# A change to a kernel

A Trainium2 kernel in Tile. Each change is traced through the code before it is run; then its result is given, and at the end why.

## The inputs

From the reference program:

~~~python
D_MODEL = 1024
BATCH = 1
SEQ = 1024
DEPTH = 1
GRID_W = 64
CTX_LEN = 256
D_MIX = D_MODEL
N_GROUPS = 4
D_GROUP = D_MIX // N_GROUPS
CONV_WIDTH = 31
FNET_HEADS = 4
FNET_HEAD_DIM = D_GROUP // FNET_HEADS
NA_HEADS = 4
NA_HEAD_DIM = D_GROUP // NA_HEADS
NA_WIN_ROWS = 8
NA_WIN_COLS = 16
NA_QBLOCK_COLS = 16
NA_KBLOCK_COLS = NA_QBLOCK_COLS + NA_WIN_COLS
SSM_GROUP_CH = 16
SSM_GROUPS = D_GROUP // SSM_GROUP_CH
SSM_STATE = 64
D_FF = 4 * D_MODEL
EPS = 1e-6
COLS_CONV = 2 * D_GROUP
COLS_FNET = D_GROUP
COLS_NA = 3 * D_GROUP
COLS_SSM = D_GROUP
IN_COLS = COLS_CONV + COLS_FNET + COLS_NA + COLS_SSM
kernel_name = "hybrid_parallel_group_dit_block"
_first_inputs = setup_inputs
_narrow_inputs = setup_inputs
~~~

The reference program's inputs, by name, type and shape:

~~~text
x: float32 [1, 1024, 1024]
c: float32 [1, 1024]
ctx: float32 [1, 256, 1024]
c_ctx: float32 [1024]
w_mod: float32 [1, 1024, 6144]
b_mod: float32 [1, 6144]
g_norm_mix: float32 [1, 1024]
w_in: float32 [1, 1024, 1792]
conv_w_dw: float32 [1, 31, 256]
conv_b_dw: float32 [1, 256]
conv_ln_g: float32 [1, 256]
conv_ln_b: float32 [1, 256]
conv_w_pw: float32 [1, 256, 256]
conv_b_pw: float32 [1, 256]
fnet_w: float32 [1, 256, 256]
fnet_b: float32 [1, 256]
na_rpb: float32 [1, 4, 15, 31]
ssm_a_re: float32 [1, 2, 16, 64]
ssm_a_im: float32 [1, 2, 16, 64]
ssm_log_dt: float32 [1, 2, 16]
ssm_b_re: float32 [1, 2, 16, 64, 16]
ssm_b_im: float32 [1, 2, 16, 64, 16]
ssm_c_re: float32 [1, 2, 16, 16, 64]
ssm_c_im: float32 [1, 2, 16, 16, 64]
ssm_d: float32 [1, 256]
ssm_w_glu: float32 [1, 256, 512]
ssm_b_glu: float32 [1, 512]
g_group: float32 [1, 1024]
w_out: float32 [1, 1024, 1024]
b_out: float32 [1, 1024]
g_norm_mlp: float32 [1, 1024]
w_ff1: float32 [1, 1024, 4096]
b_ff1: float32 [1, 4096]
w_ff2: float32 [1, 4096, 1024]
b_ff2: float32 [1, 1024]
g_final: float32 [1024]
~~~

## The kernel

This version passes the check below. Parts that the changes do not touch are left out, as marked.

~~~python
from contextlib import ExitStack
import numpy as np
import concourse.bass as bass
import concourse.tile as tile
from concourse import mybir
F32 = mybir.dt.float32
F32R = mybir.dt.float32r
I32 = mybir.dt.int32
AF = mybir.ActivationFunctionType
ALU = mybir.AluOpType
AX = mybir.AxisListType
PSUM = bass.MemoryType.PSUM
DRAM = bass.MemoryType.DRAM
P = 128
T = 1024
H = 512
TC = 256
EPS = 1e-6
MAGIC = 12582912.0
TWO_PI = 6.2831845
PI_ = 3.14159225
NQ = 190
COLS = {}
# ... lines 24 to 30 left out
NCOLS = _n
CST = {}
# ... lines 33 to 37 left out
NCST = _n
def ap(t, off, pat):
    return bass.AP(tensor=t.tensor, offset=t.offset + off, ap=[list(p) for p in pat])
def body(tc, A, out, dbg=None):
    nc = tc.nc
    V, S, G, PE, SP = nc.vector, nc.scalar, nc.gpsimd, nc.tensor, nc.sync
    dbg = dbg or {}
    es = ExitStack()
    def open_pool(name, side=None, space=None, stack=None):
        kw = dict(name=name, bufs=1)
        if space is not None:
            kw["space"] = space
        if side is not None:
            kw["side"] = side
        if space is not DRAM:
            kw["reuse_waits"] = "tile"
        return (stack or es).enter_context(tc.tile_pool(**kw))
    def tap(name, src):
        if name in dbg:
            SP.dma_start(dbg[name], src)
    const = open_pool("const", "left")
    wts = open_pool("wts", "left")
    gv = open_pool("gv", "left")
# ... lines 61 to 64 left out
    def psum_phase(**tags):
        if cur:
            cur["stack"].close()
        cur["stack"] = ExitStack()
        cur["pool"] = open_pool("psum", space=PSUM, stack=cur["stack"])
        cur["tags"] = tags
    def ps_tile(tag, name, n=512):
        return cur["pool"].tile([P, n], F32, name=name, tag=tag, bufs=cur["tags"][tag])
    def mm_tile(name="mm"):
        return ps_tile("mm", name)
    def at_tile(name="at"):
        return ps_tile("at", name)
    psum_phase(mm=2, at=4, gv=1, gn=1)
    cols = const.tile([P, NCOLS], F32, name="cols")
    SP.dma_start(cols, A["cols"])
    cst = const.tile([P, NCST], F32, name="cst")
    SP.dma_start(cst, A["cst"])
    def C(name, i=0, n=1):
        o, w = COLS[name]
        return cols[:, o + i:o + i + n]
    def K(name):
        o, w = CST[name]
        return cst[:, o:o + w]
    ident = K("ident")
    ones = const.tile([P, P], F32, name="ones")
    V.memset(ones, 1.0)
    inv256 = const.tile([P, P], F32, name="inv256")
    V.memset(inv256, 1.0 / 256)
    invc = const.tile([P, 2], F32, name="invc")
    V.memset(invc[:, 0:1], 1.0 / 1024)
    V.memset(invc[:, 1:2], 1.0 / 256)
    epsc = const.tile([P, 1], F32, name="epsc")
    V.memset(epsc, EPS)
    mod = const.tile([P, 6, 8, 2], F32, name="mod")
    gsc = const.tile([P, 8, 2], F32, name="gsc")
    gsc2 = const.tile([P, 8], F32, name="gsc2")
    gb2 = const.tile([P, 8], F32, name="gb2")
    sT = const.tile([P, 8, 32], F32, name="sT")
    V.memset(sT, 0.0)
    cc = C("cc", 0, 16)
    cth = const.tile([P, 16], F32, name="cth")
    S.activation(cth, cc, AF.Tanh, scale=0.5)
    V.scalar_tensor_tensor(sT[:, :, 0:2], cth.rearrange("p (k v) -> p k v", v=2), 1.0,
                           cc.rearrange("p (k v) -> p k v", v=2), ALU.add, ALU.mult)
    def gemv(pool, wm, n, place, pt=None):
        pg = (pt or at_tile)("pg")
# ... lines 111 to 114 left out
        rows = pool.tile([P, n], F32, name="gv_rows", tag="gv_rows", bufs=2)
        S.copy(rows, pg[:, :n])
        pc = (pt or at_tile)("pc")
# ... lines 118 to 121 left out
    def set_mod(t, k, src):
        V.tensor_scalar(mod[:, t, k, :src.shape[-1]], src, 0.5, C("b_mod", t * 8 + k), ALU.mult, ALU.add)
    def rstd_col(pool, pt, acc, n, wi):
        nb = n // P
        pa = pt("pa")
        for b in range(nb):
            PE.matmul(pa[:, b:b + 1], acc[:, b * P:(b + 1) * P], invc[:, wi:wi + 1], start=True, stop=True)
        sd = pool.tile([P, 4], F32, name="sd", tag="sd", bufs=2)
        S.activation(sd[:, :nb], pa[:, :nb], AF.Sqrt, bias=epsc)
        rc = pool.tile([P, 4], F32, name="rc", tag="rc", bufs=2)
        V.reciprocal(rc[:, :nb], sd[:, :nb])
        return rc
    def rstd_row(pt, rc, n):
        pb = pt("pb")
        for b in range(n // P):
            PE.matmul(pb[:, b * P:(b + 1) * P], rc[:, b:b + 1].to_broadcast([P, P]), ident, start=True, stop=True)
        return pb
    def rstd_bc(pool, acc, n, wi, pt):
        return rstd_row(pt, rstd_col(pool, pt, acc, n, wi), n)
    def sumsq(pool, xs, n, eng=V):
        acc = pool.tile([P, n], F32, name="acc", tag="sqa", bufs=2)
        for k in range(8):
            if k == 0:
                S.activation(acc, xs[k], AF.Square)
            else:
                sq = pool.tile([P, n], F32, name="sq", tag="nt", bufs=3)
                S.activation(sq, xs[k], AF.Square)
                eng.tensor_tensor(acc, acc, sq, ALU.add)
        return acc
    def normchunk(pool, x, n, g, sh, pb, name, tag, hpool):
        t = pool.tile([P, n], F32, name="nt", tag="nt", bufs=3)
        V.scalar_tensor_tensor(t, x, g, pb[:, :n], ALU.mult, ALU.mult)
        nb = 32 if tag == "h" else 16
        hi = hpool.tile([P, n], F32R, name=name + "h", tag=tag, bufs=nb)
        S.activation(hi, t, AF.Identity, bias=sh)
        lo = hpool.tile([P, n], F32R, name=name + "l", tag=tag, bufs=nb)
        V.scalar_tensor_tensor(lo, t, sh, hi.bitcast(F32), ALU.add, ALU.subtract)
        return hi, lo
    def modnorm(pool, acc, xs, n, gcol, scol, name, tag, hpool):
        pb = rstd_bc(pool, acc, n, 0, at_tile)
        hl_ = [normchunk(pool, xs[k], n, gcol(k), scol(k), pb, name, tag, hpool) for k in range(8)]
        return [x[0] for x in hl_], [x[1] for x in hl_]
    def load_w(src, lo_eng=None, name="w"):
        raw = wts.tile([P, 8, P], F32, name="wraw", tag="wraw", bufs=3)
        SP.dma_start(raw, src)
        hi = wts.tile([P, 8, P], F32R, name="whi", tag="whi", bufs=3)
        S.activation(hi, raw, AF.Copy)
        lo = wts.tile([P, 8, P], F32R, name="wlo", tag="wlo", bufs=3)
        (lo_eng or G).tensor_tensor(lo, raw, hi.bitcast(F32), ALU.subtract)
        return hi, lo
    def mm3(o, pairs):
        n = len(pairs)
        for i, (sh, sl, mh, ml) in enumerate(pairs):
            PE.matmul(o, sh, mh, start=i == 0, stop=False)
            PE.matmul(o, sh, ml, start=False, stop=False)
            PE.matmul(o, sl, mh, start=False, stop=i == n - 1)
    def split(dst_hi, dst_lo, src, lo_eng=None):
        S.activation(dst_hi, src, AF.Copy)
        (lo_eng or G).tensor_tensor(dst_lo, src, dst_hi.bitcast(F32), ALU.subtract)
    def group_norm_d(pool, g, src, dst):
        sq = [pool.tile([P, H], F32, name="gsq", tag="gsq", bufs=2) for _ in range(2)]
        for m in range(2):
            S.activation(sq[m], src[m], AF.Square)
        V.tensor_tensor(sq[0], sq[0], sq[1], ALU.add)
        rs = rstd_bc(pool, sq[0], H, 1, lambda name: ps_tile("gn", name))
        for m in range(2):
            V.scalar_tensor_tensor(src[m], src[m], C("g_group", 2 * g + m), rs, ALU.mult, ALU.mult)
            SP.dma_start(dst[m], src[m])
    qk_d = dram.tile([512, T], F32, name="qk_d")
    kc_d = dram.tile([256, TC], F32, name="kc_d")
    v_d = dram.tile([T, 256], F32, name="v_d")
    vc_d = dram.tile([TC, 256], F32, name="vc_d")
    u_d = dram.tile([2, P, T], F32, name="u_d")
    us_d = dram.tile([256, 8, 160], F32, name="us_d")
    kb = dram.tile([16, 16, 15, 16], F32, name="kb")
    ys_d = dram.tile([256, 8, P], F32, name="ys_d")
    yg_d = dram.tile([2, 2, P, T], F32, name="yg_d")
# ... lines 199 to 201 left out
    def load_x(hf):
        x = [p1.tile([P, 2, H], F32, name="x", tag="x", bufs=8) for _ in range(4)]
        for q in range(4):
            SP.dma_start(x[q], A["xT"][:, 2 * q:2 * q + 2, hf * H:(hf + 1) * H])
        xt.append([x[k // 2][:, k % 2, :] for k in range(8)])
    hh, hl = [[], []], [[], []]
    def norm_x(hf, pb, k):
        a_, b_ = normchunk(p1, xt[hf][k], H, gsc[:, k, 0:1], mod[:, 0, k, 0:1], pb, "x", "h", hp)
        hh[hf].append(a_)
        hl[hf].append(b_)
    pbs = []
    for hf in range(2):
        load_x(hf)
        pbs.append(rstd_bc(p1, sumsq(p1, xt[hf], H, (V, G)[hf]), H, 0, at_tile))
    FIRST = (12, 13, 8)
    cw = {}
    def load_wm(k):
        r = [p1.tile([P, 4, 256], F32, name="wm", tag="wm", bufs=3),
             wts.tile([P, 4, 256], F32, name="wm", tag="wraw", bufs=3)]
        for q in range(2):
            SP.dma_start(r[q], A["wmodA"][k][:, 4 * q:4 * q + 4, :])
        return lambda k_: r[k_ // 4][:, k_ % 4, :]
    for k in range(8):
        gemv(p1, load_wm(k), 256, lambda b, src, k=k: set_mod(b, k, src))
        V.tensor_scalar(gsc[:, k, :], mod[:, 1, k, :], 1.0, C("g_mix", k), ALU.add, ALU.mult)
        if k < 3:
            cw[FIRST[k]] = load_w(A["w_in"][FIRST[k]], V)
        for hf in range(2):
            norm_x(hf, pbs[hf], k)
    st.close()
    cts = ExitStack()
    xp = open_pool("ctxp", "left", stack=cts)
    mod_state = [0, None]
    gvp = ps_tile("gv", "gvp")
    def mods(n):
        for _ in range(n):
            i, rows = mod_state
            if i < 32:
                wm = wts.tile([P, 8, P], F32, name="wmB", tag="wraw", bufs=3)
                SP.dma_start(wm, A["wmodB"][i])
                pg = gvp[:, i % 2 * P:i % 2 * P + P]
                for k in range(8):
                    q = k % 4
                    PE.matmul(pg[32 * q:32 * q + 32, :], sT[:, k, :], wm[:, k, :], start=k < 4, stop=k >= 4,
                              skip_group_check=True)
            if rows is not None:
                t, k = divmod(i - 1, 8)
                c0 = 2 * P + 2 * (i - 1)
                PE.matmul(gvp[:, c0:c0 + 2], rows, K("sel"), start=True, stop=True, skip_group_check=True)
                if k == 7:
                    V.scalar_tensor_tensor(mod[:, 2 + t], gvp[:, c0 - 14:c0 + 2].rearrange("p (k v) -> p k v", v=2), 0.5,
                                           C("b_mod", (2 + t) * 8, 8)[:, :, None].to_broadcast([P, 8, 2]),
                                           ALU.mult, ALU.add)
            mod_state[1] = None
            if i < 32:
                mod_state[0], mod_state[1] = i + 1, gv.tile([P, P], F32, name="gv_rows", tag="gv_rows", bufs=2)
                S.copy(mod_state[1], pg)
    def x_steps(w, hf, done, tag="mm"):
        o = ps_tile(tag, "mm")
        for k in range(8):
            for i, (a_, b_) in enumerate(((w[0], hh), (w[0], hl), (w[1], hh))):
                PE.matmul(o, a_[:, k, :], b_[hf][k], start=k == 0 and i == 0, stop=k == 7 and i == 2)
                yield
        done(o)
    def x_tile(w, hf, tag="mm"):
        r = []
        for _ in x_steps(w, hf, r.append, tag):
            pass
        return r[0]
    def e2_tile(name):
        return xp.tile([P, H], F32, name=name, tag="e2", bufs=4)
    def ev_ssm(m, hf, o):
        t = e2_tile("pS").rearrange("p (j c) -> p j c", j=8)
        S.copy(t[:, ::-1, :], o.rearrange("p (c j) -> p j c", j=8))
        S.dma_start(us_d[m * P:(m + 1) * P, :, 32 + hf * 64:96 + hf * 64], t)
    def ev_k(ti, hf, o):
        t = e2_tile("kt")
        S.copy(t, o)
        S.dma_start(qk_d[(ti - 6) * P:(ti - 5) * P, hf * H:(hf + 1) * H], t)
    def ev_q(ti, hf, o):
        t = e2_tile("qt")
        S.copy(t.rearrange("p (j r c) -> p j r c", j=4, c=16), o.rearrange("p (r j c) -> p j r c", j=4, c=16))
        S.dma_start(qk_d[(ti - 6) * P:(ti - 5) * P, hf * H:(hf + 1) * H], t)
    def ev_u(ti, hf, o):
        t = e2_tile("ut")
        S.copy(t, o)
        S.dma_start(u_d[ti - 4, :, hf * H:(hf + 1) * H], t)
    ctt = []
    for k in range(8):
        ctt.append(xp.tile([P, TC], F32, name="ctt", tag="hc", bufs=16))
        SP.dma_start(ctt[k], A["ctxT"][:, k, :])
    for hf in range(2):
        for ti in FIRST:
            o = x_tile(cw[ti], hf, "gn" if ti == 8 else "mm")
            if ti >= 12:
                ev_ssm(ti - 12, hf, o)
            else:
                ev_k(ti, hf, o)
            if hf == 1:
                mods(2)
    ch, cl = modnorm(xp, sumsq(xp, ctt, TC), ctt, TC,
                     lambda k: gsc[:, k, 1:2], lambda k: mod[:, 0, k, 1:2], "c", "hc", xp)
    def c_tile(w):
        o = mm_tile()
        mm3(o[:, :TC], [(w[0][:, k, :], w[1][:, k, :], ch[k], cl[k]) for k in range(8)])
        return o
    for m in range(2):
        o = c_tile(cw[12 + m])
        pC = xp.tile([P, 8, 32], F32, name="pC", tag="pC", bufs=1)
        S.copy(pC[:, ::-1, :], o[:, :TC].rearrange("p (c j) -> p j c", j=8))
        S.dma_start(us_d[m * P:(m + 1) * P, :, 0:32], pC)
    def k_ctx(ti):
        o = c_tile(cw[ti])
        kc = xp.tile([P, TC], F32, name="kc", tag="pC", bufs=1)
        S.copy(kc, o[:, :TC])
        S.dma_start(kc_d[(ti - 8) * P:(ti - 7) * P, :], kc)
# ... lines 318 to 322 left out
    def tn(name, pool=None):
        return (pool or tp).tile([P, 16], F32, name="t_" + name)
    E_ = G
# ... lines 326 to 328 left out
    def expparts(x, pre):
# ... lines 330 to 339 left out
        ni = tp.tile([P, 16], I32, name="t_" + pre + "i")
# ... lines 341 to 343 left out
    def tt(o, a, b, op, eng=None):
        (eng or E_).tensor_tensor(o, a, b, op)
        return o
    are, aim = C("are", 0, 16), C("aim", 0, 16)
# ... lines 348 to 356 left out
    def frac(x):
        E_.tensor_scalar(kk, x, MAGIC, MAGIC, ALU.add, ALU.subtract)
        tt(x, x, kk, ALU.subtract)
# ... lines 360 to 366 left out
    S.activation(sn, tau, AF.Sin, scale=TWO_PI)
    S.activation(s2, tau, AF.Sin, scale=PI_)
    tt(cm, s2, s2, ALU.mult)
    E_.tensor_scalar(cm, cm, -2.0, 1.0, ALU.mult, ALU.mult)
    pw_r = tp.tile([P, 10, 16], F32, name="pw_r")
    pw_i = tp.tile([P, 10, 16], F32, name="pw_i")
# ... lines 373 to 393 left out
    def cmul(orr, oi, ar_, ai_, br_, bi_, shape, tg, eng, neg_i=False):
        def tmp_():
            if shape is None:
                return sp.tile([P, 2, 160], F32, name="cm", tag="ss", bufs=4).rearrange(
                    "p a b -> p (a b)")[:, :256].rearrange("p (a b) -> p a b", a=16)
            return tp.tile(shape, F32, name="cm", tag=tg, bufs=2)
# ... lines 400 to 409 left out
    def powstep(lo, n, base):
        bc = lambda t: t[:, base, None, :].to_broadcast([P, n, 16])
        cmul(pw_r[:, lo:lo + n, :], pw_i[:, lo:lo + n, :], bc(pw_r), bc(pw_i),
             pw_r[:, lo - base:lo - base + n, :], pw_i[:, lo - base:lo - base + n, :], [P, n, 16], f"pt{n}", E_)
# ... lines 414 to 417 left out
    pa_r = sp.tile([P, 10, 16], F32, name="pa_r")
    pa_i = sp.tile([P, 10, 16], F32, name="pa_i")
    pb_r = sp.tile([P, 8, 16], F32, name="pb_r")
    pb_i = sp.tile([P, 8, 16], F32, name="pb_i")
# ... lines 422 to 436 left out
    bn = [sp.tile([P, 2, 160], F32, name="bn", tag="ss", bufs=4).rearrange("p a b -> p (a b)")[:, :256]
          for _ in range(2)]
    cn = sp.tile([P, 2, 256], F32, name="cn")
# ... lines 440 to 444 left out
    bb_r = sp.tile([P, 16, 16], F32, name="bb_r")
    bb_i = sp.tile([P, 16, 16], F32, name="bb_i")
    cmul(bb_r, bb_i, bc16(zr), bc16(zi), b3(bn[0]), b3(bn[1]), None, "ss", G)
    tst.close()
    bm = sp.tile([P, 2, 16, 32], F32, name="bm")
# ... lines 450 to 452 left out
    GB = 2
    NB_ = 16 // GB
# ... lines 455 to 457 left out
    def tmp(name, w, tag):
        return sp2.tile([P, GB, w], F32, name=name, tag=tag, bufs=2)
    def tms(name, w):
        return sp.tile([P, GB, w], F32, name=name, tag="ss", bufs=4)
    cx_ = sp.tile([P, 2, GB, 240], F32, name="cx_")
    G.memset(cx_, 0.0)
    def ssm_setup(b):
# ... lines 465 to 476 left out
        ca = sp.tile([P, 2, GB, 160], F32, name="ca", tag="ca", bufs=3)
# ... lines 478 to 494 left out
        kt_ = sp.tile([32 * GB, 240], F32, name="kt_", tag="kt_", bufs=2)
# ... lines 496 to 498 left out
        tz = sp.tile([P, GB, P], F32, name="tz", tag="tz", bufs=3)
# ... lines 500 to 503 left out
        wt = sp.tile([P, GB, 2, P], F32, name="wt", tag="wt", bufs=3)
# ... lines 505 to 510 left out
    def ssm_tables(b):
        g0 = GB * b
        ph, p2 = [sp2.tile([P, GB, NQ], F32, name=n, tag=n, bufs=1) for n in ("ph", "p2")]
# ... lines 514 to 522 left out
        snt = sp2.tile([P, GB, NQ], F32, name="snt", tag="sn", bufs=2)
        cst_ = sp2.tile([P, GB, NQ], F32, name="cst_", tag="cs_", bufs=2)
        S.activation(fl(snt), fl(ph), AF.Sin, scale=-TWO_PI)
        S.activation(fl(p2), fl(ph), AF.Sin, scale=PI_)
# ... lines 527 to 529 left out
    def ssm_main(b, ca, tz, wt, snt, cst_):
        g0 = GB * b
        U = sp2.tile([P, GB, 192], F32, name="U", tag="U", bufs=2)
# ... lines 533 to 535 left out
        Ss = sp2.tile([P, 2, GB, NQ], F32, name="Ss", tag="Ss", bufs=2)
# ... lines 537 to 565 left out
        py = at_tile("py")
# ... lines 567 to 584 left out
    for hf in range(2):
# ... lines 586 to 588 left out
    for ti in (4, 5):
        w = load_w(A["w_in"][ti])
        for hf in range(2):
            ev_u(ti, hf, x_tile(w, hf))
            mods(1)
    wv = []
    for q in range(2):
        wv.append(load_w(A["w_v"][q]))
    wv = [[t.rearrange("p a b -> p (a b)").rearrange("p (k c) -> p k c", c=256) for t in w] for w in wv]
    for tb in range(10):
        o = mm_tile()
        pairs = []
        for k in range(8):
            if tb < 8:
                hf, b = divmod(tb, 4)
                a_, b_ = hh[hf][k][:, b * P:(b + 1) * P], hl[hf][k][:, b * P:(b + 1) * P]
            else:
                b = tb - 8
                a_, b_ = ch[k][:, b * P:(b + 1) * P], cl[k][:, b * P:(b + 1) * P]
            pairs.append((a_, b_, wv[k // 4][0][:, k % 4, :], wv[k // 4][1][:, k % 4, :]))
        mm3(o[:, :256], pairs)
        vt = xp.tile([P, 256], F32, name="vt", tag="vt", bufs=1)
        S.copy(vt, o[:, :256])
        if tb < 8:
            S.dma_start(v_d[tb * P:(tb + 1) * P, :], vt)
        else:
            S.dma_start(vc_d[(tb - 8) * P:(tb - 7) * P, :], vt)
    for ti in (6, 7):
        w = load_w(A["w_in"][ti])
        for hf in range(2):
            ev_q(ti, hf, x_tile(w, hf))
            mods(1)
    tap("qk", qk_d)
    tap("v", v_d)
    cts.close()
    cs = ExitStack()
    cp = open_pool("conv", "left", stack=cs)
    vs = []
    for m in range(2):
        v = cp.tile([P, T + 30], F32, name=f"cv{m}")
        V.memset(v[:, 0:15], 0.0)
        V.memset(v[:, T + 15:T + 30], 0.0)
        vs.append(v)
    wdw = cp.tile([P, 62], F32, name="wdw")
    V.tensor_scalar(wdw, C("w_dw", 0, 62), 0.5, None, ALU.mult)
    def conv_in(m):
        w = load_w(A["w_in"][2 + m])
        gth = [cp.tile([P, H], F32, name="cth", tag="csq", bufs=2) for _ in range(2)]
        for hf in range(2):
            S.activation(gth[hf], x_tile(w, hf), AF.Tanh, scale=0.5)
        w = load_w(A["w_in"][m])
        for hf in range(2):
            V.scalar_tensor_tensor(vs[m][:, 15 + hf * H:15 + (hf + 1) * H], gth[hf], 1.0, x_tile(w, hf),
                                   ALU.add, ALU.mult)
    sh = open_pool("shared", "left", stack=cs)
    ka = open_pool("keys", "left", stack=cs)
    gl = ExitStack()
    gp = open_pool("glu", "left", stack=gl)
    q4 = lambda name, dt=F32: sh.tile([P, T], dt, name=name, tag="q4", bufs=9)
    fwr = gp.tile([P, 2, 256], F32, name="fwr", tag="gsq", bufs=2)
    SP.dma_start(fwr, A["w_fnet"])
    fwh = gp.tile([P, 2, 256], F32R, name="fwh")
    fwl = gp.tile([P, 2, 256], F32R, name="fwl")
    split(fwh, fwl, fwr)
    zz = q4("zz")
    altr, z5 = zz[0:1, 0:257], zz[0:1, 512:768]
    SP.dma_start(altr, A["alt"])
    ut = [q4("fu") for _ in range(2)]
    for m in range(2):
        SP.dma_start(ut[m], u_d[m])
    dft = []
    for i in range(2):
        dft.append(q4("dft").rearrange("p (a b) -> p a b", a=4))
        SP.dma_start(dft[i], A["dft"][:, 4 * i:4 * i + 4, :])
    ue, uo = [], []
    for m in range(2):
        t = q4("eo")
        ue.append(t[:, 0:H])
        uo.append(t[:, H:T])
        V.tensor_copy(ue[m][:, 0:1], ut[m][:, 0:1])
        V.memset(uo[m][:, 0:1], 0.0)
# ... lines 670 to 675 left out
    Z = []
# ... lines 677 to 707 left out
    for m in range(2):
        pp, pq = ws[m]
        ws[m] = w = q4("ab")
        S.copy(w[:, 0:H], pp)
        S.copy(w[:, H:T], pq)
    for m in range(2):
        w = ws[m]
        a_, b_ = gp.tile([P, H], F32, name="fa", tag="gsq", bufs=2), gp.tile([P, H], F32, name="fb", tag="gsq", bufs=2)
        V.tensor_tensor(a_[:, 0:256], w[:, 0:256], w[:, 256:512], ALU.add)
        V.tensor_tensor(a_[:, 256:512], w[:, 0:256], w[:, 256:512], ALU.subtract)
        G.tensor_tensor(b_[:, 0:256], w[:, 512:768], w[:, 768:1024], ALU.add)
        V.tensor_tensor(b_[:, 256:512], w[:, 512:768], w[:, 768:1024], ALU.subtract)
        f = q4("ff")
        V.tensor_copy(f[:, 0:1], a_[:, 0:1])
        V.tensor_tensor(f[:, 1:256], a_[:, 1:256], b_[:, 0:255], ALU.subtract)
        V.tensor_copy(f[:, 256:257], b_[:, 511:512])
        V.tensor_tensor(f[:, 511:256:-1], a_[:, 257:512], b_[:, 256:511], ALU.add)
        V.tensor_copy(f[:, 512:513], a_[:, 256:257])
        G.tensor_tensor(f[:, 513:768], a_[:, 257:512], b_[:, 256:511], ALU.subtract)
        V.tensor_copy(f[:, 768:769], b_[:, 255:256])
        V.tensor_tensor(f[:, T - 1:768:-1], a_[:, 1:256], b_[:, 0:255], ALU.add)
        if m == 0:
            tap("f0", f)
        fh.append(q4("fh", F32R))
        fl_.append(q4("fl_", F32R))
        split(fh[m], fl_[m], f)
    norms = []
    for hf in range(2):
        sl = slice(hf * H, (hf + 1) * H)
        yf = q4("yf").rearrange("p (m c) -> p m c", m=2)
        for m in range(2):
            ms = slice(m * P, (m + 1) * P)
            o = at_tile("fo")
            mm3(o, [(fwh[:, k, ms], fwl[:, k, ms], fh[k][:, sl], fl_[k][:, sl]) for k in range(2)])
            S.activation(yf[:, m, :], o, AF.Identity, bias=C("b_fnet", m))
        if "y_f0" in dbg:
            SP.dma_start(dbg["y_f0"][:, sl], yf[:, 0, :])
        norms.append((1, [yf[:, m, :] for m in range(2)], [yg_d[0, m, :, sl] for m in range(2)]))
    for a_ in norms:
        group_norm_d(gp, *a_)
    h2 = lambda t: t.rearrange("p (m c) -> p m c", m=2)
    gr = h2(q4("gr"))
    SP.dma_start(gr, A["w_glu"])
    gh, glo = h2(q4("gh", F32R)), h2(q4("glo", F32R))
    split(gh, glo, gr)
    bg = gp.tile([P, 4], F32, name="bg")
    V.tensor_scalar(bg, C("b_glu", 0, 4), 0.5, None, ALU.mult)
    yv = ap(ys_d, 0, [[T, P], [P * T, 2], [1, T]])
    for hf in range(2):
        sl = slice(hf * H, (hf + 1) * H)
        ysb = h2(q4("ysb"))
        SP.dma_start(ysb, yv[:, :, sl])
        yh, yl = h2(q4("yh", F32R)), h2(q4("yl", F32R))
        split(yh, yl, ysb, V)
        ths = []
        for m in range(2):
            og, oa = at_tile("og"), at_tile("oa")
            for o, c in ((og, 2 + m), (oa, m)):
                cs_ = slice(c * P, (c + 1) * P)
                mm3(o, [(gh[:, k, cs_], glo[:, k, cs_], yh[:, k], yl[:, k]) for k in range(2)])
            th = gp.tile([P, H], F32, name="gth", tag="gth", bufs=4)
            S.activation(th, og, AF.Tanh, scale=0.5, bias=bg[:, 2 + m:3 + m])
            a1 = gp.tile([P, H], F32, name="ga", tag="gsq", bufs=2)
            S.activation(a1, oa, AF.Identity, scale=0.5, bias=bg[:, m:m + 1])
            V.scalar_tensor_tensor(th, th, 1.0, a1, ALU.add, ALU.mult)
            ths.append(th)
            if "y_sm" in dbg:
                for i in range(4):
                    SP.dma_start(dbg["y_sm"][m, :, 4 * hf + i:T:8], th[:, i * P:(i + 1) * P])
        norms.append((3, ths, [yg_d[1, m, :, sl] for m in range(2)]))
    for a_ in norms[2:]:
        group_norm_d(gp, *a_)
    vcx = ka.tile([P, 2, 256], F32, name="vcx")
    SP.dma_start(vcx, ap(vc_d, 0, [[256, P], [P * 256, 2], [1, 256]]))
    bts = []
    for jc in range(3):
        bts.append(ka.tile([P, 1024], F32, name=f"bt{jc}"))
        G.memset(bts[jc][:, 384:640], 0.0)
    JC, C0 = (0, 1, 1, 2), (0, 8, 24, 32)
    NU = 32
    heads, windows, state = {}, {}, {}
    unit = lambda n: (n // 16, n // 4 % 4, n % 4)
    def prep_bias(q):
        if q < 8:
            rh, hd = q // 4, q % 4
            windows[q] = ka.tile([P, 12, 48], F32, name="wt_", tag="wt_", bufs=2)
            SP.dma_start(windows[q], A["rpb"][hd, :, 4 - 4 * rh:16 - 4 * rh, :])
    def prep_head(q):
        rh, hd = q // 4, q % 4
        kr, kh, kl, qq = q4("kr"), q4("kh", F32R), q4("kl", F32R), q4("qq", F32R)
        qs, qr = qq[:, :H], qq[:, H:].bitcast(F32)
        for z in range(2):
            zs = slice(64 * z, 64 * z + 64)
            SP.dma_start(kr[zs, 0:768], qk_d[256 + hd * 64:256 + hd * 64 + 64, 256 * rh:256 * rh + 768])
            SP.dma_start(kr[zs, 768:T], kc_d[hd * 64:hd * 64 + 64, :])
            SP.dma_start(qr[zs, :], qk_d[hd * 64:hd * 64 + 64, rh * H:(rh + 1) * H])
        split(kh, kl, kr, V)
        S.activation(qs, qr, AF.Copy, scale=-0.125)
        V.scalar_tensor_tensor(qs[64:128], qr[64:128], -0.125, qs[64:128].bitcast(F32), ALU.mult, ALU.subtract)
        heads[q] = kh, kl, qs
    def prep_values(p, j):
        rh, pr = divmod(p, 2)
        vw = ka.tile([P, 3, P], F32, name="vw", tag="vw", bufs=4)
        for r in range(4):
            SP.dma_start(vw[32 * r:32 * r + 32],
                         ap(v_d, (rh * 256 + r * 64 + C0[j]) * 256 + pr * P, [[256, 32], [4 * 64 * 256, 3], [1, P]]))
        state["vw", p, j] = vw
    def bias(n):
        rh, hd, j = unit(n)
        jc, side = JC[j], hd % 2
        t = bts[jc][:, 640 * side:640 * side + 384].rearrange("p (r c) -> p r c", c=32)
        b0 = (16, 8, 0)[jc]
        G.tensor_tensor(t, K("colm")[:, None, jc * 32:(jc + 1) * 32].to_broadcast([P, 12, 32]),
                        windows[n // 4][:, :, b0:b0 + 32], ALU.subtract)
        G.tensor_tensor(t, t, K("rowm")[:, rh * 12:rh * 12 + 12, None].to_broadcast([P, 12, 32]), ALU.add)
# ... lines 823 to 833 left out
    NP_TAPS = 7
    accs = [None, None]
    def tap_steps(m, hf):
        if hf == 0:
            accs[m] = cp.tile([P, T], F32, name="cacc", tag="c4", bufs=2)
        o_ = hf * H
        acc = accs[m][:, o_:o_ + H]
        w = lambda k: wdw[:, m * 31 + k:m * 31 + k + 1]
        x = lambda k: vs[m][:, o_ + k:o_ + k + H]
        pacc = cp.tile([P, H], F32, name="pacc", tag="csq", bufs=2)
        S.activation(pacc, x(0), AF.Copy, scale=w(0))
        V.tensor_scalar(acc, x(NP_TAPS), w(NP_TAPS), C("b_dw", m), ALU.mult, ALU.add)
        done = 1
        for n, k in enumerate(range(NP_TAPS + 1, 31)):
            if done < NP_TAPS and done * (30 - NP_TAPS) <= n * NP_TAPS:
                t = cp.tile([P, H], F32, name="ptmp", tag="csq", bufs=2)
                S.activation(t, x(done), AF.Copy, scale=w(done))
                G.tensor_tensor(pacc, pacc, t, ALU.add)
                done += 1
            V.scalar_tensor_tensor(acc, x(k), w(k), acc, ALU.mult, ALU.add)
            yield
        assert done == NP_TAPS
        V.tensor_tensor(acc, acc, pacc, ALU.add)
        yield
    conv_in(0)
    conv_in(1)
    mods(33)
    for hf in range(2):
        for _ in tap_steps(0, hf):
            pass
# ... lines 864 to 868 left out
    psum_phase(S=2, T=1, mm=1, ch=1)
    mp = open_pool("mix", "left", stack=cs)
    csq = lambda name, dt=F32: mp.tile([P, H], dt, name=name, tag="lsq", bufs=5)
    X = [[None] * 8, [None] * 8]
    gt1 = lambda k: mod[:, 2, k, 0:1]
    gt2 = lambda k: mod[:, 5, k, 0:1]
    gb1 = const.tile([P, 8], F32, name="gb1")
    V.tensor_tensor(gb1, mod[:, 2, :, 0], C("b_out", 0, 8), ALU.mult)
    def load_res(hf):
        for q in range(4):
            x = resp[hf].tile([P, 2, H], F32, name="X", tag="X", bufs=4)
            SP.dma_start(x, A["xT"][:, 2 * q:2 * q + 2, hf * H:(hf + 1) * H])
            for i in range(2):
                k = 2 * q + i
                X[hf][k] = x[:, i, :]
                S.activation(X[hf][k], X[hf][k], AF.Identity, bias=gb1[:, k:k + 1])
    gt_ = {}
    def g_tiles(g, hf, m):
        gt_[g, hf, m] = [gt_p.tile([P, H], F32R, name=n_, tag="g", bufs=16) for n_ in ("gh", "gl")]
        return gt_[g, hf, m]
    def g_load(g, hf):
        for m in range(2):
            hi, lo = g_tiles(g, hf, m)
            raw = csq("graw")
            if g == 1:
                SP.dma_start(raw, yg_d[0, m, :, hf * H:(hf + 1) * H])
                split(hi, lo, raw)
            else:
                raw = raw.rearrange("p (i c) -> p i c", i=8)
                SP.dma_start(raw, yg_d[1, m].rearrange("p (i c) -> p i c", i=8)[:, :, 64 * hf:64 * hf + 64])
                perm = lambda t: t.rearrange("p (c i) -> p i c", i=8)
                split(perm(hi), perm(lo), raw)
    def w_steps(g, hf):
        for q in range(2):
            wh, wl = load_w(A["w_out"][2 * g + q])
            for kk in range(4):
                k = 4 * q + kk
                o = mm_tile()
                for c in range(2):
                    hi, lo = gt_[g, hf, c]
                    for i, (a_, b_) in enumerate(((wh, hi), (wh, lo), (wl, hi))):
                        PE.matmul(o, a_[:, 2 * kk + c, :], b_, start=c == 0 and i == 0, stop=c == 1 and i == 2)
                        yield
                V.scalar_tensor_tensor(X[hf][k], o, gt1(k), X[hf][k], ALU.mult, ALU.add)
    def ch_tile(name):
        return ps_tile("ch", name)
    def rstd_steps(pool, sqs, out):
        rc = rstd_col(pool, ch_tile, sqs[0], H, 1)
        yield
        out.append(rstd_row(ch_tile, rc, H))
    lnc = mp.tile([P, 4], F32, name="lnc")
    pwh = mp.tile([P, 2, 256], F32R, name="pwh")
    pwl = mp.tile([P, 2, 256], F32R, name="pwl")
    def ln_setup():
        V.tensor_scalar(lnc[:, 0:2], C("ln_g", 0, 2), 0.5, None, ALU.mult)
        V.tensor_scalar(lnc[:, 2:4], C("ln_b", 0, 2), 0.5, None, ALU.mult)
        pwr = csq("pwr").rearrange("p (k c) -> p k c", k=2)
        SP.dma_start(pwr, A["w_pw"])
        V.tensor_scalar(pwr, pwr, 0.5, None, ALU.mult)
        split(pwh, pwl, pwr)
    def ln_steps(hf):
        sl = slice(hf * H, (hf + 1) * H)
        x = [accs[m][:, sl] for m in range(2)]
        sm = csq("csm")
        V.tensor_tensor(sm, x[0], x[1], ALU.add)
        yield
        mu = ch_tile("mu")
        PE.matmul(mu, inv256, sm, start=True, stop=True)
        sqs = []
        for m in range(2):
            V.tensor_tensor(x[m], x[m], mu, ALU.subtract)
            sqs.append(csq("csq"))
            S.activation(sqs[m], x[m], AF.Square)
        V.tensor_tensor(sqs[0], sqs[0], sqs[1], ALU.add)
        yield
        r = []
        yield from rstd_steps(mp, sqs, r)
        h, l = [], []
        for m in range(2):
            V.tensor_tensor(x[m], x[m], r[0], ALU.mult)
            th = csq("cth2")
            S.activation(th, x[m], AF.Tanh, scale=lnc[:, m:m + 1], bias=lnc[:, 2 + m:3 + m])
            V.tensor_scalar(x[m], x[m], C("ln_g", m), C("ln_b", m), ALU.mult, ALU.add)
            V.scalar_tensor_tensor(x[m], th, 1.0, x[m], ALU.add, ALU.mult)
            h.append(csq("csh", F32R))
            l.append(csq("csl", F32R))
            split(h[m], l[m], x[m])
        yield
        sqs = []
        for m in range(2):
            o = ch_tile("cpw")
            ms = slice(m * P, (m + 1) * P)
            mm3(o, [(pwh[:, k, ms], pwl[:, k, ms], h[k], l[k]) for k in range(2)])
            S.activation(x[m], o, AF.Identity, bias=C("b_pw", m))
            if "y_cv" in dbg:
                SP.dma_start(dbg["y_cv"][m, :, sl], x[m])
        for m in range(2):
            sqs.append(csq("csq2"))
            S.activation(sqs[m], x[m], AF.Square)
        V.tensor_tensor(sqs[0], sqs[0], sqs[1], ALU.add)
        yield
        r = []
        yield from rstd_steps(mp, sqs, r)
        for m in range(2):
            t = csq("gt")
            V.scalar_tensor_tensor(t, x[m], C("g_group", m), r[0], ALU.mult, ALU.mult)
            a, b = g_tiles(0, hf, m)
            split(a, b, t)
        yield
    apool = open_pool("attn", "right", stack=asx)
    yna = [apool.tile([P, 4, 256], F32, name=f"yna{rh}") for rh in range(2)]
    ssq = apool.tile([P, 2, 4], F32, name="ssq")
    pT = ps_tile("T", "p_t", 1024)
    def na_steps(rh):
        y = yna[rh]
        sd = apool.tile([P, 4], F32, name="nsd", tag="nsd", bufs=2)
        rc = apool.tile([P, 4], F32, name="nrc", tag="nrc", bufs=2)
        for j in range(4):
            t = apool.tile([P, 640], F32, name="nsq", tag="ptt", bufs=2)
            S.activation(t[:, :256], y[:, j, :], AF.Square, accum_out=ssq[:, rh, j:j + 1])
        S.activation(sd, ssq[:, rh, :], AF.Sqrt, scale=1.0 / 256, bias=epsc)
        V.reciprocal(rc, sd)
        V.tensor_tensor(y, y, rc[:, :, None].to_broadcast([P, 4, 256]), ALU.mult)
        if "y_na0" in dbg:
            SP.dma_start(dbg["y_na"][rh], y)
        yield
        for m in range(2):
            o = ch_tile("nt_")
            for j in range(4):
                PE.transpose(o[:, j * P:(j + 1) * P], y[:, j, m * P:(m + 1) * P], ident)
            pv = lambda t: t.rearrange("p (r j c) -> p j r c", j=4, c=16)
            ov = o.rearrange("p (j r c) -> p j r c", j=4, c=16)
            hi, lo = g_tiles(2, rh, m)
            t = apool.tile([P, 640], F32, name="ntk", tag="ptt", bufs=2)[:, :H]
            S.activation(pv(t), ov, AF.Copy, scale=C("g_group", 4 + m))
            split(hi, lo, t, V)
        yield
    def scores(n):
# ... lines 1007 to 1009 left out
        if j == 0:
            state["st", n // 4] = apool.tile([P, 12], F32, name="st_", tag="st_", bufs=3)
# ... lines 1012 to 1014 left out
        s_ = ps_tile("S", "p_s", 1024)[:, 128 + side * 128:768 + side * 128]
# ... lines 1016 to 1019 left out
        PE.matmul(sl_, q_, kv(kh), start=True, stop=False, skip_group_check=True)
        PE.matmul(sl_, q_, kv(kl), start=False, stop=True, skip_group_check=True)
        PE.matmul(sx, q_, kh[:, 768:], start=True, stop=False, skip_group_check=True)
        PE.matmul(sx, q_, kl[:, 768:], start=False, stop=True, skip_group_check=True)
        pr_ = apool.tile([P, 640], F32, name="pr_", tag="pr_", bufs=2)
        V.tensor_tensor_reduce(pr_, s_, bts[jc][:, 384 * side:384 * side + 640], scale=1.0, scalar=1e30, op0=ALU.add,
                               op1=ALU.min, accum_out=st_[:, j:j + 1])
        S.activation(pr_, pr_, AF.Exp, scale=-1.0, bias=st_[:, j:j + 1], accum_out=st_[:, 4 + j:5 + j])
# ... lines 1028 to 1034 left out
    def transposes(n):
        pr_ = state["p", n]
        for i in range(5):
            PE.transpose(pT[:, i * P:(i + 1) * P], pr_[:, i * P:(i + 1) * P], ident)
        ptt = apool.tile([P, 640], F32, name="ptt", tag="ptt", bufs=2)
        S.copy(ptt, pT[:, :640])
        state["t", n] = ptt
    def values(n):
        rh, hd, j = unit(n)
        po, ptt, vw = pT[:, 640:896], state["t", n], state["vw", n // 8, j]
        h_ = 64 * (hd % 2)
        for i in range(5):
            ii = i if hd % 2 == 0 else (i - 2) % 5
            rv = vw[:, ii, h_:h_ + 64] if ii < 3 else vcx[:, ii - 3, hd * 64:hd * 64 + 64]
            PE.matmul(po[:, j * 64:j * 64 + 64], ptt[:, i * P:(i + 1) * P], rv,
                      start=i == 0, stop=i == 4, skip_group_check=True)
        if hd % 2 == 1 and n + 8 < NU:
            prep_values(n // 8 + 1, j)
        if j == 3:
            st_ = state["st", n // 4]
            V.reciprocal(st_[:, 8:12], st_[:, 4:8])
            V.tensor_tensor(yna[rh][:, :, hd * 64:hd * 64 + 64], po.rearrange("p (j c) -> p j c", j=4),
                            st_[:, 8:12, None].to_broadcast([P, 4, 64]), ALU.mult)
    def bulk_steps():
        yield from w_steps(3, 0)
        yield from w_steps(1, 0)
        yield from w_steps(2, 0)
        yield from w_steps(0, 0)
    def taps():
        for hf in range(2):
            yield from tap_steps(1, hf)
    bulk, tps = bulk_steps(), taps()
    chains = {0: ln_steps(0), 1: ln_steps(1), 2: na_steps(0)}
    LN0, LN1, NA0, TAPS = 14, 22, 17, 3
    FILL, START = 6, 4
    def fill(n, it=bulk):
        for _ in range(n):
            next(it, None)
    with tc.manual_schedule(engines={mybir.EngineType.PE}):
# ... lines 1074 to 1079 left out
        for n in range(NU):
            fill(TAPS, tps)
            transposes(n)
            if n + 2 < NU:
# ... lines 1084 to 1088 left out
            if n == 19:
                for g in (3, 1):
                    g_load(g, 1)
            for i, at in enumerate((LN0, LN1, NA0)):
                if n >= at:
                    next(chains[i], None)
        values(NU - 1)
        for i in range(3):
            fill(100, chains[i])
        fill(1000)
    V.scalar_tensor_tensor(gsc2, mod[:, 4, :, 0], 1.0, C("g_mlp", 0, 8), ALU.add, ALU.mult)
    V.tensor_tensor(gb2, mod[:, 5, :, 0], C("b_ff2", 0, 8), ALU.mult)
    for _ in na_steps(1):
        pass
    asx.close()
    cs.close()
    psum_phase(mm=3, at=5)
    resp.append(open_pool("res1", "left"))
    load_res(1)
    nrm = open_pool("nrm", "right")
    hm0 = open_pool("hm0", "right")
    mods_of = lambda hf, pool, tag: modnorm(nrm, sumsq(nrm, X[hf], H), X[hf], H, lambda k: gsc2[:, k:k + 1], lambda k: mod[:, 3, k, 0:1],
                                            "m", tag, pool)
    nh, nl = [None, None], [None, None]
    def mid_norm(hf, pool, tag):
        nh[hf], nl[hf] = mods_of(hf, pool, tag)
        for k in range(8):
            V.tensor_scalar(X[hf][k], X[hf][k], gb2[:, k:k + 1], None, ALU.add)
    ORDER = (6, 7, 2, 3, 0, 1, 4, 5)
    def w_part(o, w, cs_, first, last):
        for c in cs_:
            hi, lo = gt_[c // 2, 1, c % 2]
            PE.matmul(o, w[0][:, c, :], hi, start=first and c == cs_[0], stop=False)
            PE.matmul(o, w[0][:, c, :], lo, start=False, stop=False)
            PE.matmul(o, w[1][:, c, :], hi, start=False, stop=last and c == cs_[-1])
    def w_close(k, o):
        V.scalar_tensor_tensor(X[1][k], o, gt1(k), X[1][k], ALU.mult, ALU.add)
    held = []
# ... lines 1127 to 1143 left out
    NB = 4
    NBLK = 32 // NB
    acc = [nrm.tile([P, H], F32, name="acc", tag="sqa", bufs=2) for hf in range(2)]
    def ff1(fi, hf, w):
        o = mm_tile()
        mm3(o, [(w[0][:, k, :], w[1][:, k, :], nh[hf][k], nl[hf][k]) for k in range(8)])
        r = fin.tile([P, H], F32, name="fr", tag="fr", bufs=4)
        S.activation(r, o, AF.Relu, bias=C("b_ff1", fi))
        q = fin.tile([P, H], F32, name="fq", tag="fr", bufs=4)
        G.tensor_tensor(q, r, r, ALU.mult)
        a = fin.tile([P, H], F32R, name="fhi", tag="fh", bufs=22)
        b = fin.tile([P, H], F32R, name="flo", tag="fh", bufs=22)
        S.activation(a, q, AF.Copy)
        V.tensor_tensor(b, q, a.bitcast(F32), ALU.subtract)
        return a, b
    def ff2(k, hf, w, hid, last):
        o = at_tile("f2")
        mm3(o, [(w[0][:, NB * (k % 2) + f, :], w[1][:, NB * (k % 2) + f, :], *hid[f, hf]) for f in range(NB)])
        x = X[hf][k]
        V.scalar_tensor_tensor(x, o, gt2(k), x, ALU.mult, ALU.add)
        if last:
            if k == 0:
                S.activation(acc[hf], x, AF.Square)
            else:
                sq = nrm.tile([P, H], F32, name="sq", tag="nt", bufs=3)
                S.activation(sq, x, AF.Square)
                V.tensor_tensor(acc[hf], acc[hf], sq, ALU.add)
    def halves(split_, n, load, step):
        if split_:
            for hf in range(2):
                for i in range(n):
                    step(i, hf, load_w(load(i)))
        else:
            for i in range(n):
                w = load_w(load(i))
                for hf in range(2):
                    step(i, hf, w)
    for blk in range(NBLK):
        hid = {}
        def step1(f, hf, w):
            hid[f, hf] = ff1(blk * NB + f, hf, w)
        def step2(k2, hf, w):
            for k in (2 * k2, 2 * k2 + 1):
                ff2(k, hf, w, hid, blk == NBLK - 1)
            if blk == NBLK - 1 and k2 == 3:
                final(hf)
        def final(hf):
            pb = rstd_bc(nrm, acc[hf], H, 0, at_tile)
            for k in range(8):
                x = X[hf][k]
                V.scalar_tensor_tensor(x, x, C("g_final", k), pb, ALU.mult, ALU.mult)
                SP.dma_start(out[:, k, hf * H:(hf + 1) * H], x)
# ... lines 1196 to 1199 left out
def _colv(v):
    return np.ascontiguousarray(v.reshape(-1, P).T)
def ssm_d(d):
    o = np.zeros((2, 2, 32, 8), np.float32)
    o[:, :, :16] = d.reshape(8, 2, 16).transpose(1, 2, 0)
    return o.reshape(P, 8)
def prep(inp):
    a = {k: np.asarray(v) for k, v in inp.items()}
    A = {}
# ... lines 1209 to 1211 left out
    wm = a["w_mod"][0].reshape(8, P, 6, 8, P)
# ... lines 1213 to 1245 left out
    A = {k: np.ascontiguousarray(v, dtype=np.float32) for k, v in A.items()}
# ... lines 1247 to 1260 left out
    sel = np.zeros((P, 2))
# ... lines 1262 to 1288 left out
def kernel(**inputs):
    import concourse.bacc as bacc
    from concourse.bass_utils import run_bass_kernel_spmd
    A = prep(inputs)
    nc = bacc.Bacc("TRN2", target_bir_lowering=False, num_devices=1)
    aps = {k: nc.dram_tensor("in_" + k, v.shape, F32, kind="ExternalInput").ap() for k, v in A.items()}
    out = nc.dram_tensor("out_0", (P, 8, T), F32, kind="ExternalOutput").ap()
    with tile.TileContext(nc, schedule_with_timeline_sim=True) as tc:
        body(tc, aps, out)
    r = run_bass_kernel_spmd(nc, [{"in_" + k: v for k, v in A.items()}], core_ids=[0])
    o = np.asarray(r.results[0]["out_0"])
    return np.ascontiguousarray(o.transpose(2, 1, 0).reshape(1, T, 1024))
~~~

## The check

Each version is built for the chip and then run in the instruction-level simulator with its race detector on. The run must end, and the outputs must be finite and agree with the reference within bounds. A version can fail by a data race, a semaphore race, a deadlock, NaN or inf, wrong values, a read of memory that it has not written, or a refusal by the build. The simulator fills memory that was never written with NaN and refuses most reads of bytes that still belong to an earlier tile. Tile gives a tile its slot at its first write; tiles of one tag take their slots in the order in which the code first writes them, while other ready work may be reordered; a deadlock over slots is found when the kernel is built. The race detector takes semaphore waits and drains, with what follows from them, as order. Queue order serves between TensorE's matmuls and transposes, except in the row-tile case below; on another engine it does not order a compute instruction's write after an earlier compute instruction's read, whatever the distance. It also counts as data races, when nothing orders them, two engines on one PSUM bank and 32-partition quadrant, reads included; two matmuls from different row tiles of one tiling mode into one bank and quadrant; and two Pool instructions in which different Q7 cores both read or both write the same 16 partitions, the cores being counted from each operand's start partition. A wait on an engine's compute instruction covers its earlier compute instructions. Most reads of SBUF or PSUM bytes last written under another tensor's name are refused, padding included.

## Change 1, to the kernel above

~~~diff
--- before.py
+++ after.py
@@ -232,11 +232,12 @@
     cts = ExitStack()
     xp = open_pool("ctxp", "left", stack=cts)
     mod_state = [0, None]
+    MODS = 16
     gvp = ps_tile("gv", "gvp")
     def mods(n):
         for _ in range(n):
             i, rows = mod_state
-            if i < 32:
+            if i < MODS:
                 wm = wts.tile([P, 8, P], F32, name="wmB", tag="wraw", bufs=3)
                 SP.dma_start(wm, A["wmodB"][i])
                 pg = gvp[:, i % 2 * P:i % 2 * P + P]
@@ -253,7 +254,7 @@
                                            C("b_mod", (2 + t) * 8, 8)[:, :, None].to_broadcast([P, 8, 2]),
                                            ALU.mult, ALU.add)
             mod_state[1] = None
-            if i < 32:
+            if i < MODS:
                 mod_state[0], mod_state[1] = i + 1, gv.tile([P, P], F32, name="gv_rows", tag="gv_rows", bufs=2)
                 S.copy(mod_state[1], pg)
     def x_steps(w, hf, done, tag="mm"):
@@ -279,7 +280,7 @@
         S.copy(t, o)
         S.dma_start(qk_d[(ti - 6) * P:(ti - 5) * P, hf * H:(hf + 1) * H], t)
     def ev_q(ti, hf, o):
-        t = e2_tile("qt")
+        t = qt_[ti][:, hf * H:(hf + 1) * H]
         S.copy(t.rearrange("p (j r c) -> p j r c", j=4, c=16), o.rearrange("p (r j c) -> p j r c", j=4, c=16))
         S.dma_start(qk_d[(ti - 6) * P:(ti - 5) * P, hf * H:(hf + 1) * H], t)
     def ev_u(ti, hf, o):
@@ -613,12 +614,6 @@
             S.dma_start(v_d[tb * P:(tb + 1) * P, :], vt)
         else:
             S.dma_start(vc_d[(tb - 8) * P:(tb - 7) * P, :], vt)
-    for ti in (6, 7):
-        w = load_w(A["w_in"][ti])
-        for hf in range(2):
-            ev_q(ti, hf, x_tile(w, hf))
-            mods(1)
-    tap("qk", qk_d)
     tap("v", v_d)
     cts.close()
     cs = ExitStack()
@@ -645,6 +640,49 @@
     gl = ExitStack()
     gp = open_pool("glu", "left", stack=gl)
     q4 = lambda name, dt=F32: sh.tile([P, T], dt, name=name, tag="q4", bufs=9)
+    conv_in(0)
+    conv_in(1)
+    qt_ = {}
+    for ti in (6, 7):
+        qt_[ti] = q4("qt")
+        w = load_w(A["w_in"][ti])
+        for hf in range(2):
+            ev_q(ti, hf, x_tile(w, hf))
+            mods(1)
+    tap("qk", qk_d)
+    norms = []
+    h2 = lambda t: t.rearrange("p (m c) -> p m c", m=2)
+    gr = h2(q4("gr"))
+    SP.dma_start(gr, A["w_glu"])
+    gh, glo = h2(q4("gh", F32R)), h2(q4("glo", F32R))
+    split(gh, glo, gr)
+    bg = gp.tile([P, 4], F32, name="bg")
+    V.tensor_scalar(bg, C("b_glu", 0, 4), 0.5, None, ALU.mult)
+    yv = ap(ys_d, 0, [[T, P], [P * T, 2], [1, T]])
+    for hf in range(2):
+        sl = slice(hf * H, (hf + 1) * H)
+        ysb = h2(q4("ysb"))
+        SP.dma_start(ysb, yv[:, :, sl])
+        yh, yl = h2(q4("yh", F32R)), h2(q4("yl", F32R))
+        split(yh, yl, ysb, V)
+        ths = []
+        for m in range(2):
+            og, oa = at_tile("og"), at_tile("oa")
+            for o, c in ((og, 2 + m), (oa, m)):
+                cs_ = slice(c * P, (c + 1) * P)
+                mm3(o, [(gh[:, k, cs_], glo[:, k, cs_], yh[:, k], yl[:, k]) for k in range(2)])
+            th = gp.tile([P, H], F32, name="gth", tag="gth", bufs=4)
+            S.activation(th, og, AF.Tanh, scale=0.5, bias=bg[:, 2 + m:3 + m])
+            a1 = gp.tile([P, H], F32, name="ga", tag="gsq", bufs=2)
+            S.activation(a1, oa, AF.Identity, scale=0.5, bias=bg[:, m:m + 1])
+            V.scalar_tensor_tensor(th, th, 1.0, a1, ALU.add, ALU.mult)
+            ths.append(th)
+            if "y_sm" in dbg:
+                for i in range(4):
+                    SP.dma_start(dbg["y_sm"][m, :, 4 * hf + i:T:8], th[:, i * P:(i + 1) * P])
+        norms.append((3, ths, [yg_d[1, m, :, sl] for m in range(2)]))
+    for a_ in norms:
+        group_norm_d(gp, *a_)
     fwr = gp.tile([P, 2, 256], F32, name="fwr", tag="gsq", bufs=2)
     SP.dma_start(fwr, A["w_fnet"])
     fwh = gp.tile([P, 2, 256], F32R, name="fwh")
@@ -731,7 +769,6 @@
         fh.append(q4("fh", F32R))
         fl_.append(q4("fl_", F32R))
         split(fh[m], fl_[m], f)
-    norms = []
     for hf in range(2):
         sl = slice(hf * H, (hf + 1) * H)
         yf = q4("yf").rearrange("p (m c) -> p m c", m=2)
@@ -743,38 +780,6 @@
         if "y_f0" in dbg:
             SP.dma_start(dbg["y_f0"][:, sl], yf[:, 0, :])
         norms.append((1, [yf[:, m, :] for m in range(2)], [yg_d[0, m, :, sl] for m in range(2)]))
-    for a_ in norms:
-        group_norm_d(gp, *a_)
-    h2 = lambda t: t.rearrange("p (m c) -> p m c", m=2)
-    gr = h2(q4("gr"))
-    SP.dma_start(gr, A["w_glu"])
-    gh, glo = h2(q4("gh", F32R)), h2(q4("glo", F32R))
-    split(gh, glo, gr)
-    bg = gp.tile([P, 4], F32, name="bg")
-    V.tensor_scalar(bg, C("b_glu", 0, 4), 0.5, None, ALU.mult)
-    yv = ap(ys_d, 0, [[T, P], [P * T, 2], [1, T]])
-    for hf in range(2):
-        sl = slice(hf * H, (hf + 1) * H)
-        ysb = h2(q4("ysb"))
-        SP.dma_start(ysb, yv[:, :, sl])
-        yh, yl = h2(q4("yh", F32R)), h2(q4("yl", F32R))
-        split(yh, yl, ysb, V)
-        ths = []
-        for m in range(2):
-            og, oa = at_tile("og"), at_tile("oa")
-            for o, c in ((og, 2 + m), (oa, m)):
-                cs_ = slice(c * P, (c + 1) * P)
-                mm3(o, [(gh[:, k, cs_], glo[:, k, cs_], yh[:, k], yl[:, k]) for k in range(2)])
-            th = gp.tile([P, H], F32, name="gth", tag="gth", bufs=4)
-            S.activation(th, og, AF.Tanh, scale=0.5, bias=bg[:, 2 + m:3 + m])
-            a1 = gp.tile([P, H], F32, name="ga", tag="gsq", bufs=2)
-            S.activation(a1, oa, AF.Identity, scale=0.5, bias=bg[:, m:m + 1])
-            V.scalar_tensor_tensor(th, th, 1.0, a1, ALU.add, ALU.mult)
-            ths.append(th)
-            if "y_sm" in dbg:
-                for i in range(4):
-                    SP.dma_start(dbg["y_sm"][m, :, 4 * hf + i:T:8], th[:, i * P:(i + 1) * P])
-        norms.append((3, ths, [yg_d[1, m, :, sl] for m in range(2)]))
     for a_ in norms[2:]:
         group_norm_d(gp, *a_)
     vcx = ka.tile([P, 2, 256], F32, name="vcx")
@@ -855,9 +860,7 @@
         assert done == NP_TAPS
         V.tensor_tensor(acc, acc, pacc, ALU.add)
         yield
-    conv_in(0)
-    conv_in(1)
-    mods(33)
+    mods(1)
     for hf in range(2):
         for _ in tap_steps(0, hf):
             pass
@@ -1063,9 +1066,32 @@
     def taps():
         for hf in range(2):
             yield from tap_steps(1, hf)
+    def mod_steps():
+        for i in range(mod_state[0], 32, 2):
+            wm = []
+            for q in range(2):
+                wm.append(wts.tile([P, 8, P], F32, name="wmB", tag="wraw", bufs=3))
+                SP.dma_start(wm[q], A["wmodB"][i + q])
+            yield
+            pg = ch_tile("pg")
+            rows = []
+            for q in range(2):
+                for k in range(8):
+                    c = k % 4
+                    PE.matmul(pg[32 * c:32 * c + 32, q * P:(q + 1) * P], sT[:, k, :], wm[q][:, k, :], start=k < 4,
+                              stop=k >= 4, skip_group_check=True)
+                rows.append(gv.tile([P, P], F32, name="gv_rows", tag="gv_rows", bufs=2))
+                S.copy(rows[q], pg[:, q * P:(q + 1) * P])
+            yield
+            for q in range(2):
+                PE.matmul(pg[:, 2 * P + 2 * q:2 * P + 2 * q + 2], rows[q], K("sel"), start=True, stop=True,
+                          skip_group_check=True)
+            t, k = divmod(i, 8)
+            V.scalar_tensor_tensor(mod[:, 2 + t, k:k + 2], pg[:, 2 * P:2 * P + 4].rearrange("p (k v) -> p k v", v=2), 0.5,
+                                   C("b_mod", (2 + t) * 8 + k, 2)[:, :, None].to_broadcast([P, 2, 2]), ALU.mult, ALU.add)
     bulk, tps = bulk_steps(), taps()
-    chains = {0: ln_steps(0), 1: ln_steps(1), 2: na_steps(0)}
-    LN0, LN1, NA0, TAPS = 14, 22, 17, 3
+    chains = {0: ln_steps(0), 1: ln_steps(1), 2: na_steps(0), 3: mod_steps()}
+    LN0, LN1, NA0, MOD, TAPS = 14, 22, 17, 2, 3
     FILL, START = 6, 4
     def fill(n, it=bulk):
         for _ in range(n):
@@ -1089,11 +1115,11 @@
             if n == 19:
                 for g in (3, 1):
                     g_load(g, 1)
-            for i, at in enumerate((LN0, LN1, NA0)):
+            for i, at in enumerate((LN0, LN1, NA0, MOD)):
                 if n >= at:
                     next(chains[i], None)
         values(NU - 1)
-        for i in range(3):
+        for i in range(4):
             fill(100, chains[i])
         fill(1000)
     V.scalar_tensor_tensor(gsc2, mod[:, 4, :, 0], 1.0, C("g_mlp", 0, 8), ALU.add, ALU.mult)
~~~

### Trace

1. Hunks in order.
 - `MODS = 16`: `mods` issues items 0..15 only. It touches `gvp`, tag `wraw`, tag `gv_rows` and `mod[:, 2]`, `mod[:, 3]`.
 - `ev_q`: the staging tile becomes a half of `qt_[ti]` in tag `q4`, instead of tag `e2`.
 - The (6, 7) loop leaves the place before `cts.close()`.
 - After `q4` is defined come `conv_in(0)`, `conv_in(1)`, the (6, 7) loop, and the GLU block with its group norms. Among the tags they touch are `csq`, `mm`, `q4`, `at`, `gsq`, `gth`, `gn`.
 - `norms = []` and the GLU block leave their old places; `norms[2:]` stays.
 - `mods(33)` becomes `mods(1)`.
 - `mod_steps` is new. It touches tag `wraw` (3 slots), tag `ch` (1 slot), tag `gv_rows` (2 slots) and `mod[:, 4]`, `mod[:, 5]`.
 - `chains[3]` is added, with `MOD = 2`, and the closing loop becomes `range(4)`.

2. Count of `mods`. Printed calls are 3 × `mods(2)` = 6, four for (4, 5), four for (6, 7), and one at the end: 15 in all. Items 0..15 take 16 calls and the closing of item 15 one more, so 17 are needed. The loop `for hf in range(2):` before (4, 5) has its body left out, and so have parts around `ssm_main`; two calls there would make 17. That cannot be settled from the printed lines, and no verdict rests on it. With 17 calls, item 15 gives `divmod(15, 8)` = (1, 7), so `mod[:, 3]` is written and `mod_state[0]` is 16. Surplus calls do nothing, because `rows` is None and i is not below 16.

3. Indices in `mod_steps`. `range(16, 32, 2)` has eight trips. i=16 gives t=2, k=0 and writes `mod[:, 4, 0:2]`; i=22 gives k=6 and writes `mod[:, 4, 6:8]`; i=30 gives t=3, k=6 and writes `mod[:, 5, 6:8]`. The bias slice `C("b_mod", 32, 2)` for i=16 matches `(2 + t) * 8 + k`. `gsc2` and `gb2` read these after the manual block, and `gb1` reads only `mod[:, 2]`. The data flow is right.

4. `ev_q`. `qt_[ti][:, hf * H:(hf + 1) * H]` is [128, 512], and 4·8·16 = 512 fits the rearrangement. Each half is written before its DMA reads it. `qt_` is filled before the printed call of `ev_q`. `prep_head` reads `qk_d`; its printed load of `qr` runs from `qk_d` rows that the moved loop still writes ahead of the attention setup. This closes.

5. The moved GLU block. `h2`, `gr`, `gh`, `glo`, `bg` and `yv` are defined before use. At most `gr`, `gh`, `glo`, `ysb`, `yh`, `yl` plus the two `qt` tiles are live at once in program order, which is 8 of 9 `q4` slots; the second trip needs only slots that are free or whose tiles' readers come earlier. `gth` holds four tiles for its four slots, and `group_norm_d` ends their life. `norms` then holds two GLU entries; the fnet entries are appended, and `norms[2:]` takes exactly those. This closes.

6. `conv_in` earlier. `vs`, `wdw` and `cp` exist by then, and the two `cth` tiles in `csq` are read before the next pair is written. The taps read `vs` later. This closes.

7. PSUM use of `pg` in `mod_steps`. The columns are 0:128 and 128:256 for the weights and 256:260 for `sel`: 1040 bytes of a 2 KiB bank. The Trainium skill's PSUM page says a starting matmul clears the written-bits of the whole bank in its quadrants. For q=1 that happens when the q=0 sums are already finished, and the `sel` matmuls accumulate nothing. All matmuls contract 128 partitions, so no two row tiles meet. The values are safe.

8. Does `wraw` run out? A trip holds two of three slots from its load to its matmuls in the next n. `load_w` in `w_steps` comes every 4 × 6 = 24 bulk steps. With `FILL` = 6 that is one per about four n, so at most one raw tile falls between. The fill lines are left out, so this is only likely, but nothing printed breaks it.

9. Does `ch`, with `psum_phase(S=2, T=1, mm=1, ch=1)`, have room? `pg = ch_tile("pg")` is taken, its matmuls and copies follow, then there is a `yield`. The next resumption writes `pg[:, 2 * P + ...]` and lets Vector read it. So the single `ch` slot is held across a yield. Call the parts A (load), B (`pg` matmuls), C (`sel` and the Vector read); C of one trip and A of the next share one `next`.
 - n=2: A0. n=3: B0. n=4: C0, A1. n=5: B1.
 - In general B_j is at n = 3 + 2j and C_j at n = 4 + 2j.
 - Middle trip j=3: B3 at n=9, C3 at n=10. No other printed chain runs yet, so the slot is free.
 - Last trip j=7: B7 at n=17, C7 at n=18.

10. The other chains against that. `LN0` = 14, and in each n the order is 0, 1, 2, 3.
 - n=14: `ln_steps(0)` writes `csm` and uses no `ch` tile. Then C5, A6.
 - n=15: `ln_steps` writes `mu` in `ch` and Vector reads it, with all its readers emitted here. Then B6 writes pg6, which takes `ch` after `mu`.
 - n=16: `ln_steps` enters `rstd_steps`, and `rstd_col` takes `pa = pt("pa")` from `ch` and issues its matmuls. Only afterwards does chain 3 issue C6: the `sel` matmuls into pg6 and the Vector read.

11. Could C6 pass ahead of `pa`? The loop sits inside `tc.manual_schedule(engines={mybir.EngineType.PE})`, so TensorE instructions keep the written order. The `pa` matmul needs the only `ch` slot. That slot is released after every accessor of pg6, C6's Vector read included. This read needs the `sel` matmuls, which stand behind the `pa` matmul on TensorE. Neither can move: a cycle.

12. Could an unseen line remove the overlap? Fewer `mods` calls would not shorten chain 3. The chain loop, its order and its thresholds are printed. A second meeting exists: pg7 is taken at n=17, and at n=18 `ln_steps` asks for `cpw` in `ch`, as does `na_steps` for `nt_`, all ahead of C7. Before the change, `mu`, `pa`, `pb`, `cpw` and `nt_` each had all their accesses between two yields, except `pb`. That tile is `r[0]`, taken and read within one resumption after the yield in `rstd_steps`, so it closes too. Only `pg` crosses a yield.

13. Weighing. The `mods` count and the `wraw` spacing rest partly on lines left out and look sound. The `ch` cycle at n=16 follows from printed lines on every schedule that keeps TensorE's order. The forecast is that slot allocation finds no way on, and the build reports a deadlock before anything is simulated.

Verdict before the run: it deadlocks (chance of passing: 5 in 100).

### Result

The version deadlocked.

~~~text
DeadlockException: Deadlock detected!
Tile kl_4559 (needed by I-4568, InstTensorTensor from kernel.py::180) is waiting for a slot of tag 'q4' of pool 'shared' (bufs=9); all of that tag's slots are held by kh_4087, kh_4310, kh_4558, kl_4088, kl_4311, kr_4557, qq_4089, qq_4312, qq_4560.
Tile pa_4522 (needed by I-4523, InstMatmult from kernel.py::128) is waiting for a slot of tag 'ch' of pool 'psum' (bufs=1); all of that tag's slots are held by pg_4458.
Tile vw_4878 (needed by I-4879, InstDMACopy from kernel.py::817) is waiting for a slot of tag 'vw' (without tag= or offset=, a tile's tag is its name) of pool 'keys' (bufs=4); all of that tag's slots are held by vw_4336, vw_4399, vw_4444, vw_4515.
Tile wraw_5278 (needed by I-5279, InstDMACopy from kernel.py::166) is waiting for a slot of tag 'wraw' (without tag= or offset=, a tile's tag is its name) of pool 'wts' (bufs=3); all of that tag's slots are held by wmB_4534, wmB_4536, wraw_5165.
Tile whi_5167 (needed by I-5168, InstActivation from kernel.py::168) is waiting for a slot of tag 'whi' (without tag= or offset=, a tile's tag is its name) of pool 'wts' (bufs=3); all of that tag's slots are held by whi_4499, whi_4799, whi_4979.
If the tiles on a line above must be live at the same time, raise bufs= for their tag or give some of them another tag.
  line 1322, in kernel: with tile.TileContext(nc, schedule_with_timeline_sim=True) as tc:
~~~

## Trying a fix

Steps 9 to 11 found this fault. `pg_4458` holds the one `ch` slot across a yield, `pa_4522` waits for it, and the `sel` matmuls that would free it follow on TensorE. The repair tried here is to keep every `ch` tile inside one resumption, while `rows` alone cross the yield.

~~~diff
--- before.py
+++ after.py
@@ -1084,4 +1084,5 @@
                 S.copy(rows[q], pg[:, q * P:(q + 1) * P])
             yield
+            pg = ch_tile("pc")
             for q in range(2):
                 PE.matmul(pg[:, 2 * P + 2 * q:2 * P + 2 * q + 2], rows[q], K("sel"), start=True, stop=True,
~~~

The weight tile now ends with its two row copies, and the new tile ends with the Vector read, so C6 and C7 need nothing held across a yield. The two `gv_rows` slots suffice, and only the four written columns are read. The other lines of the message look like followers of the stalled TensorE. The remaining risk is the `mods` count and `wraw` spacing, which rest partly on left-out lines. Chance of passing: 87 in 100.

The patched version passed the check.

The run confirms that a `ch` tile taken after the second yield of `mod_steps` removes the deadlock, and that the other waits in the message went with it. The patch cures the fault and adds one more turn in the one-slot tag `ch` per trip; the staging over two resumptions stays. The try's words "need nothing held across a yield" and "`rows` alone cross the yield" hold for tag `ch` at the second yield only: `rows` stay held over that yield in `gv_rows`, and the two `wm` tiles are held over the first in `wraw`. The same line covers the meeting at n=18. The pass bears out the forecast's reading of left-out lines on the `mods` count and `wraw` spacing only for this check, and the patched version was not run on a chip.

## Why change 1 failed

The deciding rule comes from the printed code and the slot rule: under `manual_schedule` TensorE keeps the written order, and a slot of a tag with `ch=1` is freed only after the last access to its tile. A tile whose last matmuls are written behind another chain's request for that slot can never be finished. Before the change no `ch` tile was held across a yield, and that protected the same `rstd_col` lines.

On a chip. The build stops while the instructions are being ordered, so no program exists and nothing reaches a chip.

The trace in hindsight. Steps 9 to 11 decided it and hold. Step 12 has a false phrase, "except `pb`": `pb` is no exception, since `rstd_row` and both reads of `r[0]` fall in one resumption, as the step itself then finds. Its second meeting, at n=18, is gone from the patched version, where each `ch` tile ends before the next yield. Step 2 (15 printed `mods` calls, 17 needed) and step 8 (`wraw` spacing) rested on left-out lines. The patched version leaves both unchanged, so neither stops the check.

To carry over. When a generator is added to interleaved chains that share a one-slot PSUM tag under a fixed TensorE order, check that no access to a tile of that tag needs a TensorE instruction written behind another chain's request for the tag. If those accesses wait for no slot of another tag that a later TensorE instruction frees, and the chain itself asks for no other tile of the tag before the tile's last access, it is enough that every access to the tile falls between two yields, or that no other chain asks for the tag in the gap.
